# One adaLN transformer step with compressed, selected and windowed attention

A Trainium2 kernel in Tile, and a series of changes to it. Each change is traced through the code, then its result is given.

The kernel keeps 1056 columns, 1024 of a prompt and 32 of samples, as feature-major tiles and walks them in the three chunks of `CH`. Normalised activations and weights are split into an F32R `hi` and `lo` part, and each product of such a pair on the tensor engine is three matmuls accumulated in PSUM. The up projection works on pairs of weight tiles: `pair` combines `a22` and the weight sums `s1` to `s4` with prepared operands `T1` to `T4` and `B22`, and adds the products into `ua` and `ug`, whose convolved and gated result goes to `ff_d`. Long-lived tiles share 24 slots of tag `"S"`, while weights pass through the `"raw"`, `"hi"` and `"lo"` slots. Tile places the semaphores from the tiles that each instruction reads and writes, and `tc.issue_after` adds ordering edges where the code asks for them.

## The inputs

The reference program's inputs, by name, type and shape:

~~~text
x_prompt: float32 [1, 1024, 1024]
x_sample: float32 [8, 4, 1024]
cache_kv: float32 [1, 640, 128, 4, 2, 64]
state_kv_win: float32 [1, 8, 512, 2, 2, 64]
state_ffn_conv: float32 [1, 8, 2, 5632]
page_table: int32 [8, 64]
c_prompt: float32 [1, 1024]
c_sample: float32 [8, 1024]
w_ada: float32 [1, 1024, 6144]
b_ada: float32 [1, 6144]
g_norm1: float32 [1, 1024]
w_in: float32 [1, 1024, 4376]
ln_v_g: float32 [1, 512]
ln_v_b: float32 [1, 512]
w_spatial: float32 [1, 4, 128, 128]
b_spatial: float32 [1, 4, 128]
cmp_pe: float32 [1, 2, 64, 64]
cmp_w1: float32 [1, 2, 64, 64, 64]
cmp_b1: float32 [1, 2, 64]
cmp_w2: float32 [1, 2, 64, 64]
cmp_b2: float32 [1, 2, 64]
w_branch_a: float32 [1, 512, 1024]
w_branch_b: float32 [1, 512, 1024]
w_out: float32 [1, 1024, 1024]
g_norm2: float32 [1, 1024]
w_up: float32 [1, 1024, 5632]
w_conv: float32 [1, 3, 5632]
b_conv: float32 [1, 5632]
w_down: float32 [1, 2816, 1024]
g_final: float32 [1024]
~~~

## The kernel

This version passes the check below. Parts that the changes do not touch are left out, as marked.

~~~python
from contextlib import ExitStack
import concourse.bass as bass
import concourse.tile as tile
from concourse import mybir
F32 = mybir.dt.float32
F32R = mybir.dt.float32r
BF = mybir.dt.bfloat16
I32 = mybir.dt.int32
AF = mybir.ActivationFunctionType
OP = mybir.AluOpType
AX = mybir.AxisListType
PSUM = bass.MemoryType.PSUM
R = 1056
NP = 1024
CH = ((0, 384), (384, 768), (768, 1056))
HR, HB = 528, 264
EPS = 1e-6
NEG = -1e30
AHEAD = 2
S2, S3 = 4, 2
EARLY = 8
TILES = (4, 5, 1, 6, 0, 7, 2, 3)
YP = (0, 1, 3, 5, 7), (2, 5)
VD = (0, 2, 4, 6, 8)
SCALE = {1: "dppd", 2: "ppddppdd"}
THIRD = (0, 1)
class TP:
    count = 0
    def __init__(self, pool):
        self.pool = pool
    def __call__(self, shape, dt=F32, tag=None, bufs=None):
        TP.count += 1
        kw = {"name": f"t{TP.count}"}
        if tag is not None:
            kw["tag"] = tag
            kw["bufs"] = bufs
        return self.pool.tile(shape, dt, **kw)
    def release(self):
        self.pool.release()
def step_kernel(tc, A):
    nc = tc.nc
    sync, act, dve, pool, pe = nc.sync, nc.scalar, nc.vector, nc.gpsimd, nc.tensor
    def mm(out, lhsT, rhs, start, stop):
        return pe.matmul(out, lhsT, rhs, start=start, stop=stop)
    def behind(ins):
        queue = ExitStack()
        for i in ins:
            queue.enter_context(tc.issue_after(i.ins))
        return queue
    def new_pool(name, side=None):
        kw = {} if side is None else {"side": side}
        return TP(tc.alloc_tile_pool(name=name, bufs=1, reuse_waits="tile", **kw))
    dram = TP(tc.alloc_tile_pool(name="dram", bufs=1, space=bass.MemoryType.DRAM))
    def psum_pool(n):
        return TP(tc.alloc_tile_pool(name=f"psum{n}", bufs=1, reuse_waits="tile", space=PSUM))
    psum = psum_pool(0)
    def pA():
        return psum([128, 512], F32, "A", 4)
    def pT():
        return psum([128, 512], F32, "T", 2)
    def pU():
        return psum([128, 512], F32, "U", 2)
    def pD():
        return psum([128, 2, 512], F32, "D", 2)
    def pM():
        return psum([128, 512], F32, "M", 4)
    C = new_pool("consts")
    C2 = new_pool("consts2", "right")
    S = new_pool("slots")
    NS = 24
    def slot(dt=F32):
        return S([128, R], dt, "S", NS)
# ... lines 73 to 106 left out
    def part(shift, mask):
        a = tmpi([128, 1], I32)
        dve.tensor_scalar(a, pi, shift, mask, op0=OP.logical_shift_right, op1=OP.bitwise_and)
        f = tmpi([128, 1])
        dve.tensor_copy(f, a)
        return f
    def col(shift, mask, n=128):
        a = tmpi([128, n], I32)
        dve.tensor_scalar(a, ci[:, 0:n], shift, mask, op0=OP.logical_shift_right, op1=OP.bitwise_and)
        f = tmpi([128, n])
        dve.tensor_copy(f, a)
        return f
# ... lines 119 to 158 left out
    W = new_pool("weights", "right")
# ... lines 160 to 170 left out
    X = R0([128, 8, R])
    xs = [X[:, k] for k in range(8)]
    def x_load(c):
        a, b = CH[c]
        for k in (0, 4):
            sync.dma_start(X[:, k:k + 4, a:b], A["xT"][k:k + 4, :, a:b].rearrange("k p r -> p k r"))
# ... lines 177 to 188 left out
    WP = 524
    def ada_load(ch, raw, per, queue):
        tiles = []
        for p0 in range(0, 8, per):
            t = raw()
            queue.dma_start(t, A["w_ada"][ch][:, p0 * 512:(p0 + per) * 512])
            tiles.append(t)
        return tiles
    def ada_chunk(ch, tiles, per, own, bank, bank2):
        ps = bank()
        for h in range(2):
            for g in range(4):
                k = 4 * h + g
                mm(ps[32 * g:32 * g + 32], sc[:, k], tiles[k // per][:, (k % per) * 512:(k % per + 1) * 512],
                   h == 0, h == 1)
        modev = own()
        yield act.copy(modev, ps)
        pt = bank2()
        v = pt[:, 0:64].rearrange("p (f c) -> p f c", c=16)
        for f in range(4):
            mm(v[:, f, 0:9], modev[:, f * 128:(f + 1) * 128], rep[:, 0:9], True, True)
        dve.tensor_tensor(mod[:, ch * 4:ch * 4 + 4], v[:, :, 0:9],
                          bada[:, ch * 4:ch * 4 + 4, None].to_broadcast([128, 4, 9]), op=OP.add)
    def mod_scale(which, norm, f=0, n=8):
        m = C([128, n, 9])
        dve.tensor_scalar(m, mod[:, which * 8 + f:which * 8 + f + n], 1.0, None, op0=OP.add)
        dve.tensor_tensor(m, m, g123[:, norm, f:f + n, None].to_broadcast([128, n, 9]), op=OP.mult)
        return m
    def row_sums(pv, ts):
        w = ts[0].shape[1]
        for i in range(-(-w // 128)):
            n = min(128, w - 128 * i)
            for k, t in enumerate(ts):
                m = mm(pv[0:n, i:i + 1], t[:, 128 * i:128 * i + n], ones, k == 0, k == len(ts) - 1)
        return m
    def rstd_rows(acc, a, b, pv=None):
        w = b - a
        m1 = None
        if pv is None:
            pv = pT()
            m1 = row_sums(pv, [acc])
        nt = -(-w // 128)
        v = C([128, 4], F32, "rs", 3)
        dve.memset(v, 1.0)
        full = w // 128
        dve.tensor_scalar(v[:, 0:full], pv[:, 0:full], 1.0 / 1024, EPS, op0=OP.mult, op1=OP.add)
        if full < nt:
            n = w - 128 * full
            dve.tensor_scalar(v[0:n, full:nt], pv[0:n, full:nt], 1.0 / 1024, EPS, op0=OP.mult, op1=OP.add)
        y = newton_rsqrt(v, 4)
        pr = pU()
        for i in range(nt):
            n = min(128, w - 128 * i)
            m2 = pe.transpose(pr[:, 128 * i:128 * i + n], y[0:n, i:i + 1].to_broadcast([n, 128]), ident[0:n, 0:n])
        return pr[:, 0:w], m1, m2
    def newton_rsqrt(v, n):
        y = C([128, n], F32, f"rs_y{n}", 3)
# ... lines 246 to 252 left out
        return y
    def modulate(t, f, scale, shift, a, b, eng=dve):
        e = min(b, NP) - a
        act.activation(t[:, 0:e], t[:, 0:e], AF.Identity, scale=scale[:, f, 0:1], bias=shift[:, f, 0:1])
        if b > NP:
            ts = t[:, e:b - a].rearrange("p (b t) -> p b t", t=4)
            eng.tensor_tensor(ts, ts, scale[:, f, 1:9, None].to_broadcast([128, 8, 4]), op=OP.mult)
            eng.tensor_tensor(ts, ts, shift[:, f, 1:9, None].to_broadcast([128, 8, 4]), op=OP.add)
    def split(t, hi, lo):
        act.copy(hi, t)
        dve.tensor_tensor(lo, t, hi.bitcast(F32), op=OP.subtract)
    RB = R0([128, R])
    def x_stats(c):
        a, b = CH[c]
        sq = [R0([128, 384], F32, "sq", 8)[:, 0:b - a] for k in range(8)]
        for k in range(8):
            act.activation(sq[k], xs[k][:, a:b], AF.Square)
            if c != 1 and k:
                (pool if c else dve).tensor_tensor(sq[0], sq[0], sq[k], op=OP.add)
        pv = pT()
        row_sums(pv, sq if c == 1 else sq[0:1])
        act.copy(RB[:, a:b], rstd_rows(None, a, b, pv)[0])
    def x_mult(c):
        a, b = CH[c]
        for k in range(8):
            (pool if k % 3 == 2 else dve).tensor_tensor(xs[k][:, a:b], xs[k][:, a:b], RB[:, a:b], op=OP.mult)
    def wload(src, n):
        raw = W([128, WP], F32, "raw", RAWS)[:, 0:n]
        wq.dma_start(raw, src)
        hi = W([128, WP], F32R, "hi", 4)[:, 0:n]
        lo = W([128, WP], F32R, "lo", 4)[:, 0:n]
        split(raw, hi, lo)
        return hi, lo
    def rows_weights(ch):
        return [wload(A["w_rows"][ch][:, p0 * 262:(p0 + 2) * 262], 524) for p0 in range(0, 8, 2)]
    half = lambda: slot()[:, 0:1024]
    early = {ch: ada_load(ch, half, 2, sync) for ch in (0, 2, 1, 3)}
    wr = rows_weights(2)
    x_load(1)
    x_load(2)
    x_stats(0)
    x_mult(0)
    for ch in (0, 2, 1, 3):
        for _ in ada_chunk(ch, early[ch], 2, lambda: slot()[:, 0:512], pU, pT):
            pass
    ptab = C2([8, 64], I32)
    act.dma_start(ptab, A["pt"])
    dve.tensor_scalar(ptab, ptab, 0, 639, op0=OP.max, op1=OP.min)
    w1s = [slot() for _ in range(4)]
    for i in range(4):
        sync.dma_start(w1s[i][:, 0:1024], A["w1"][:, i * 8:(i + 1) * 8].rearrange("p d c -> p (d c)"))
    pec = R1([128, 32, 2])
    act.dma_start(pec, A["pe"])
    w2 = C2([128, 2, 64])
    dve.memset(w2, 0.0)
# ... lines 308 to 312 left out
    for h in range(2):
        act.dma_start(b2k[64 * h:64 * h + 64], A["b2"][0:64])
    b2v = C2([128, 2, 64])
    act.dma_start(b2v, bass.AP(tensor=A["b2"].tensor, offset=A["b2"].offset + 64, ap=[[0, 128], [0, 2], [1, 64]]))
    wq = act
    A1 = [mod_scale(1, 0, f, 4) for f in (0, 4)]
    B1 = mod[:, 0:8]
    hh = [slot(F32R) for _ in range(8)]
    hl = [slot(F32R) for _ in range(8)]
    def h_tile(k, a, b):
        t = xs[k][:, a:b]
        e = min(b, NP) - a
        if k % 3 == 1:
            act.activation(t[:, 0:e], t[:, 0:e], AF.Identity, scale=A1[k // 4][:, k % 4, 0:1], bias=B1[:, k, 0:1])
        else:
            dve.tensor_scalar(t[:, 0:e], t[:, 0:e], A1[k // 4][:, k % 4, 0:1], B1[:, k, 0:1], op0=OP.mult, op1=OP.add)
        if b > NP:
            ts = t[:, e:b - a].rearrange("p (b t) -> p b t", t=4)
            dve.tensor_tensor(ts, ts, A1[k // 4][:, k % 4, 1:9, None].to_broadcast([128, 8, 4]), op=OP.mult)
            dve.tensor_tensor(ts, ts, B1[:, k, 1:9, None].to_broadcast([128, 8, 4]), op=OP.add)
        hi = act.copy(hh[k][:, a:b], t)
        return hi, (pool if k % 3 == 2 else dve).tensor_tensor(hl[k][:, a:b], t, hh[k][:, a:b].bitcast(F32),
                                                                 op=OP.subtract)
    def weights_t(src, K):
        hi, lo = [], []
        for p0 in range(0, K, 4):
            n = min(4, K - p0)
            a, b = wload(src[:, p0 * 128:(p0 + n) * 128], n * 128)
            for i in range(n):
                hi.append(a[:, i * 128:(i + 1) * 128])
                lo.append(b[:, i * 128:(i + 1) * 128])
        return hi, lo
    def products(w, xh, xl, a, b, evac, behind=(), bank=pA):
        ps = bank()[:, 0:b - a]
        K = len(xh)
        for k in reversed(range(K)):
            with ExitStack() as queue:
                for step, ins in behind:
                    if K - 1 - k >= step:
                        queue.enter_context(tc.issue_after(ins.ins))
                mm(ps, w[0][k], xh[k][:, a:b], k == K - 1, False)
                mm(ps, w[0][k], xl[k][:, a:b], False, False)
                mm(ps, w[1][k], xh[k][:, a:b], False, k == 0)
        evac(a, b, ps)
    def dense(src, K, xh, xl, evac, load_weights=weights_t):
        w = load_weights(src, K)
        for a, b in CH:
            products(w, xh, xl, a, b, evac)
    def after(t):
        dve.tensor_copy(t[0:1, 0:1], G[0:1, 6, 12:13])
        return t
    G = C2([128, 9, 24])
    vs_new = C2([128, 256])
    dve.memset(vs_new, 0.0)
    def rows(ch, steps=[(tt, k) for tt in range(9) for k in range(8)]):
        hi, lo = [], []
        for a, b in wr:
            for i in range(2):
                hi.append(a[:, i * 262:(i + 1) * 262])
                lo.append(b[:, i * 262:(i + 1) * 262])
        banks = {}
        for tt, k in steps:
            n = 128 if tt < 8 else 32
            c0 = tt * 128
            x0 = min(c0, R - 128)
            if k == 0:
                banks[tt] = pA()[:, 0:262]
            ps = banks[tt]
            mm(ps, hh[k][:, x0:x0 + 128], hi[k], k == 0, False)
            mm(ps, hh[k][:, x0:x0 + 128], lo[k], False, False)
            mm(ps, hl[k][:, x0:x0 + 128], hi[k], False, k == 7)
            if k < 7:
                continue
            ps = ps[c0 - x0:128]
            dve.tensor_copy(G[0:n, tt, 6 * ch:6 * ch + 6], ps[:, 256:262])
            if ch < 2:
                if ch == 0 and tt in VD:
                    dve.tensor_copy(vn[tt][:, ch * 256:(ch + 1) * 256], ps[:, 0:256])
                else:
                    act.copy(vn[tt][:, ch * 256:(ch + 1) * 256], ps[:, 0:256])
                if ch == 1:
                    act.activation(vn[tt], vn[tt], AF.Gelu_apprx_tanh)
                continue
            rk = R1([128, 256], F32, "rk", 3)[0:n]
            act.copy(rk, ps[:, 0:256])
            pool.dma_start(A["o_rows"][ch - 2][c0:c0 + n], rk)
            if ch == 3:
                if tt == 8:
                    dve.tensor_copy(vs_new[0:32], rk)
                continue
            if tt < 8:
                v = rk.rearrange("p (s h e d) -> p s h e d", s=2, h=2, e=2)
                for be in range(2):
                    for dh in range(2):
                        (dve if dh else pool).tensor_copy(
                            xb[64 * dh:64 * dh + 64, :, :, 2 * tt + be, :].rearrange("p d s h -> p s h d"),
                            v[64 * be:64 * be + 64, :, :, dh, :])
    LATE = 9
    KC, VC = slot(), slot()
    kc_of = lambda b: KC[:, b * 128:(b + 1) * 128]
    vc_of = lambda b: VC[:, b * 128:(b + 1) * 128]
    def w1(d, s):
        return w1s[d // 8][:, (d % 8) * 128 + 64 * s:(d % 8) * 128 + 64 * s + 64]
# ... lines 416 to 423 left out
            def load():
                return nc.values_load_multi_w_load_instructions(
                    ptab[i // 64:i // 64 + 1, i % 64:i % 64 + 4], engines=[kind],
                    min_val=0, max_val=639, skip_runtime_bounds_check_because="the table was clamped on chip")[1]
# ... lines 428 to 439 left out
    def compress_load(n):
        b, half = n // 2, n % 2
        home = "b" if n >= LATE and n % 2 else "a"
        st = (R2B if home == "b" else PG)([128, 32, 256], F32, "st", 1)
        load_pages([(st[:, i], A["pcmp"], b * 64 + half * 32 + i) for i in range(32)], freed.get(home),
                   () if n == 5 else (1, 4, 6))
        paged[n] = st, home
    def compress(n):
        if n not in paged:
            compress_load(n)
        st, home = paged.pop(n)
        ps = pU()
        for d in range(32):
            for s in range(2):
                m = mm(ps[64 * s:64 * s + 64, 0:128], w1(d, s),
                       st[:, :, s * 128 + 4 * d:s * 128 + 4 * d + 4], d == 0, d == 31)
            if d == 0 and hidden:
                compress_end(m)
        return n, ps, home
    def compress_act(n, ps, home):
        g = PG([128, 2, 64], F32, "g", 1)
        freed[home] = act.activation(g.rearrange("p h n -> p n h"), ps[:, 0:128].rearrange("p (n h) -> p n h", h=2),
                                     AF.Gelu_apprx_tanh, bias=b1t)
        hidden.append((n, g))
    def compress_end(m=None):
        n, g = hidden.pop()
        b, half = n // 2, n % 2
        q0 = 64 * half
        pt = (pT if n >= 14 else pU)()
        with behind([m] if m else []):
            for h in range(2):
                mm(pt[64 * h:64 * h + 64, 0:64], w2[:, 0], g[:, h], True, True)
            for h in range(2):
                mm(pt[q0:q0 + 64, 64 + 64 * h:128 + 64 * h], g[:, h], w2[:, 1], True, True)
        with tc.high_priority() if n >= 14 else ExitStack():
            dve.tensor_scalar(kc_of(b)[:, 64 * half:64 * half + 64], pt[:, 0:64], b2k, None, op0=OP.add)
            dve.tensor_tensor(vc_of(b)[q0:q0 + 64], pt[q0:q0 + 64, 64:192],
                              b2v[q0:q0 + 64].rearrange("p h d -> p (h d)"), op=OP.add)
    last = []
    xc = R1([128, 32, 2, 33])
    xb = xc[:, :, :, 0:32].rearrange("p d s (n h) -> p d s n h", h=2)
    pool.tensor_copy(xc[:, :, :, 32], pec)
    for c in range(3):
        with behind(last):
            for k in range(8):
                last = h_tile(k, *CH[c])
        if c < 2:
            x_stats(c + 1)
            x_mult(c + 1)
        rows(2, [(tt, k) for h in (range(4), range(4, 8)) for tt in range(3 * c, 3 * c + 3) for k in h])
    R0.release()
    PG = new_pool("pages")
    with behind(last):
        wr = rows_weights(3)
    rows(3)
    wr = rows_weights(0)
    first = compress(0)
    kcb = C2([128, 2, 16])
    dve.memset(kcb, 0.0)
    vcb = C2([128, 4, 128])
    dve.memset(vcb, 0.0)
    ps = pU()
    for d in range(32):
        for s in range(2):
            mm(ps[64 * s:64 * s + 64, 0:33], w1(d, s), xc[:, d, s], d == 0, d == 31)
    dve.tensor_tensor(b1t, ps[:, 32:33], b1, op=OP.add)
    gp = R1([128, 32])
    act.activation(gp.rearrange("p (h n) -> p n h", h=2), ps[:, 0:32].rearrange("p (n h) -> p n h", h=2),
                   AF.Gelu_apprx_tanh, bias=b1t)
    pt = pT()
    for h in range(2):
        mm(pt[64 * h:64 * h + 64, 0:16], w2[0:64, 0], gp[0:64, 16 * h:16 * h + 16], True, True)
    for h in range(2):
        dve.tensor_scalar(kcb[64 * h:64 * h + 64, h], pt[64 * h:64 * h + 64, 0:16],
                          b2k[64 * h:64 * h + 64], None, op0=OP.add)
    pt = pT()
    mm(pt[0:32, 0:64], gp[64:128], w2[64:128, 1], True, True)
    vt = R1([32, 64])
    dve.tensor_tensor(vt, pt[0:32, 0:64], b2v[0:32, 0], op=OP.add)
    for j in range(4):
        dve.tensor_tensor(vcb[32 * j:32 * j + 32, j].rearrange("p (h d) -> p h d", h=2),
                          vt[:, None, :].to_broadcast([32, 2, 64]), hblk, op=OP.mult)
    compress_act(*first)
    R1.release()
    RV = new_pool("rv", "right")
# ... lines 525 to 527 left out
    lnb = after(RV2([128, 512], F32, "sg", 2))
    sync.dma_start(lng, bass.AP(tensor=A["ln"].tensor, offset=A["ln"].offset, ap=[[0, 128], [1, 512]]))
    sync.dma_start(lnb, bass.AP(tensor=A["ln"].tensor, offset=A["ln"].offset + 512, ap=[[0, 128], [1, 512]]))
    wspf = after(RV2([128, 512]))
    wsp = wspf.rearrange("p (g t) -> p g t", g=4)
    sync.dma_start(wsp, A["wspT"])
    pool.affine_select(out=wsp, in_=wsp, pattern=[[0, 4], [1, 128]], compare_op=OP.is_ge,
                       fill=0.0, base=0, channel_multiplier=-1)
    bspf = after(RV2([128, 512]))
    bsp = bspf.rearrange("p (g t) -> p g t", g=4)
    sync.dma_start(bsp, bass.AP(tensor=A["b_sp"].tensor, offset=A["b_sp"].offset,
                                ap=[[0, 128], [128, 4], [1, 128]]))
    wsp4 = RV2([32, 4, 4])
    for b in range(8):
        sync.dma_start(wsp4[4 * b:4 * b + 4], A["wspT"][0:4, :, 0:4])
    wsps = RV2([32, 4, 8, 4])
    for g in range(4):
        dve.tensor_tensor(wsps[:, g], wsp4[:, g, None, :].to_broadcast([32, 8, 4]),
                          tri32[0:32].rearrange("p (b t) -> p b t", t=4), op=OP.mult)
    rows(0)
    wr = rows_weights(1)
    compress_act(*compress(1))
    rows(1)
    compress_act(*compress(2))
    mv = RV2([128, 9, 2])
    dve.memset(mv, 1.0)
    for tt in range(9):
        n = 128 if tt < 8 else 32
        st = RV2([128, 6], F32, "bn", 2)[0:n]
        dve.bn_stats(st, vn[tt])
        dve.bn_aggr(mv[0:n, tt], st)
    vv = C2([128, 9])
    dve.tensor_scalar(vv, mv[:, :, 1], EPS, None, op0=OP.add)
    y = newton_rsqrt(vv, 9)
    for tt in range(9):
        n = 128 if tt < 8 else 32
        dve.tensor_scalar(vn[tt], vn[tt], mv[0:n, tt, 0:1], y[0:n, tt:tt + 1],
                          op0=OP.subtract, op1=OP.mult)
        dve.tensor_tensor(vn[tt], vn[tt], lng[0:n], op=OP.mult)
        dve.tensor_tensor(vn[tt], vn[tt], lnb[0:n], op=OP.add)
    sync.dma_start(A["o_vch"], vn[8])
    act.activation(G[:, 0:8], G[:, 0:8], AF.Tanh, scale=0.5)
    act.activation(G[0:32, 8], G[0:32, 8], AF.Tanh, scale=0.5)
# ... lines 571 to 574 left out
    def merge_gate(j, sg):
        dense(A["w_t"][10 + j], 8, hh, hl,
              lambda a, b, ps, sg=sg: act.activation(sg[:, a:b], ps, AF.Tanh, scale=0.5))
        dve.tensor_scalar(sg, sg, 0.5, 0.5, op0=OP.mult, op1=OP.add)
        stored.append(pool.dma_start(sig_d[j], sg))
        return sg
    ya_d = dram([4, 128, R])
    for j in range(4):
        u = slot()
        dense(A["w_t"][j], 8, hh, hl,
              lambda a, b, ps, u=u: act.activation(u[:, a:b], ps, AF.Gelu_apprx_tanh))
        for s in range(3):
# ... lines 587 to 608 left out
    QB = C2([128, 8, 2, 4, 4])
    dve.memset(QB, 0.0)
    k_new = C2([128, 2, 32])
    def query(j):
        q = slot()
        dense(A["w_t"][4 + j], 8, hh, hl,
              lambda a, b, ps, t=q: act.mul(t[:, a:b], ps, 0.125))
        for h in range(2):
            dve.tensor_copy(QB[64 * h:64 * h + 64, :, h, :, j],
                            q[64 * h:64 * h + 64, NP:R].rearrange("p (b t) -> p b t", t=4))
        pool.dma_start(q_d[j], q)
    kr_of = []
    def key(j):
        kr = slot()
        kr_of.append(kr)
        dense(A["w_t"][8 + j], 8, hh, hl, lambda a, b, ps, t=kr: act.copy(t[:, a:b], ps))
        dve.tensor_copy(k_new[:, j], kr[:, NP:R])
        pool.dma_start(A["o_k"][j], kr)
        if j == 1:
            for b in range(8):
                pool.dma_start(A["o_wsk"][b][:, 508:512], kr[:, NP + 4 * b:NP + 4 * b + 4])
    GR = C2([128, 2, 3])
    GS = C2([128, 8])
    MB = C2([128, 8, 32])
    YCW = C2([128, 2, 128])
    def small(w, tag, bufs):
        return C2([128, w], F32, tag, bufs)
    def blocks(gr, bank):
# ... lines 637 to 663 left out
        MA = small(128, "pa", 3)
# ... lines 665 to 715 left out
    KX = new_pool("kx", "right")
    R3 = new_pool("r3", "right")
    KH, KL = [], []
# ... lines 719 to 747 left out
    VV = [slot(), slot()]
# ... lines 749 to 761 left out
    def page_buffer():
        n = len(uses)
        uses.append(None)
        assert n < 4 or uses[n - 4] is not None
        return n, R3S([128, 4, 4, 256], F32, f"st{n % 4}", 1), uses[n - 4] if n >= 4 else None
    YS = R3([128, 8, 32])
# ... lines 768 to 902 left out
    def ada_late():
        ch = next(ada_next)
        use, st, _ = page_buffer()
        st = st.rearrange("p a b c -> p (a b c)")
        for p0 in (0, 2048):
            sync.dma_start(st[:, p0:p0 + 2048], A["w_ada"][ch][:, p0:p0 + 2048])
        part = ada_chunk(ch, [st], 8, lambda: R3([128, 544], F32, "su", 2)[:, 0:512], pM, pM)
        uses[use] = next(part)
        return part
    def v_of(kt, branch, h):
        c0 = (kt % 4) * 256 + branch * 128 + 64 * h
        return VV[kt // 4][:, c0:c0 + 64]
# ... lines 915 to 945 left out
    def span_of(i, branch):
        first = max(0, i - 4) if branch else 0
        return first, i + 1 - first
    def scores(n, branch, heads):
# ... lines 950 to 954 left out
        L = 128 * nk
# ... lines 956 to 969 left out
        P = slot()
# ... lines 971 to 982 left out
    def attend(n):
        if n >= len(units):
            return []
        i, _ = units[n]
        state[n] = R3([128, 2, 2], F32, "m4", 4), R3([128, 2, 2], F32, "s4a", 4), {}
        return [lambda b=b, hs=hs: scores(n, b, hs) for b in range(2) for hs in (((0,), (1,)) if i >= 4 else ((0, 1),))]
    def turn(n):
# ... lines 990 to 992 left out
        probs = state[n][2]
        def group(parts):
            pt = pM()
            c = 0
# ... lines 997 to 1020 left out
    def norm(n):
        i, j = units[n]
        s4 = state[n][1]
        dve.reciprocal(s4, s4)
        dve.tensor_tensor(s4, s4, G[:, i, 8:24].rearrange("p (b h g) -> p b h g", b=2, h=2)[:, :, :, j], op=OP.mult)
        f = R3([128, 256], F32, "f4", 1)
        pool.tensor_copy(f.rearrange("p (b h d) -> p b h d", b=2, h=2), s4[:, :, :, None].to_broadcast([128, 2, 2, 64]))
        state[n] += f,
# ... lines 1029 to 1047 left out
    pending = []
    def later(steps, wait):
        pending.append([wait, steps])
    def one_more():
        for p in list(pending):
# ... lines 1053 to 1070 left out
            def turning():
                turned[m] = sel_turn(m, held[m][2])
                yield from ()
# ... lines 1074 to 1089 left out
    def ya_split(j):
        a, l = slot(F32R), slot(F32R)
        split(ya[j], a, l)
        ah.append(a)
        al.append(l)
    def near_turning(gr):
        near_turn(gr)
        yield from ()
# ... lines 1098 to 1182 left out
    W = new_pool("weights3", "right")
    def raw_load(src, late=lambda t: t):
        t = late(W([128, 512], F32, "raw", 6))[:, 0:src.shape[1]]
        sync.dma_start(t, src)
        return t
    def weights(src, K, late=lambda t: t):
        w = [], []
        for k in range(0, K, 4):
            hi, lo = parts(raw_load(src[:, 128 * k:128 * min(k + 4, K)], late))
            w[0].extend(hi)
            w[1].extend(lo)
        return w
    def parts(x):
        n = x.shape[1]
        hi, lo = (W([128, 512], F32R, tag, 4)[:, 0:n] for tag in ("hi", "lo"))
        split(x, hi, lo)
        return [[t[:, c:c + 128] for c in range(0, n, 128)] for t in (hi, lo)]
# ... lines 1200 to 1213 left out
        def evac(a, b, ps, t=t, m=m):
            ins = dve.tensor_tensor(t[:, a:b], t[:, a:b], ps, op=OP.mult)
            pool.tensor_tensor(t[:, a:b], ma[m][:, a:b], t[:, a:b], op=OP.add)
            late.append(lambda: split(t[:, a:b], mh[m][:, a:b], ml[m][:, a:b]))
            if len(late) > 1:
                with tc.issue_after(ins.ins):
                    late.pop(0)()
# ... lines 1221 to 1223 left out
    def residual(x, f, gate, a, b, ps, base):
        e = min(b, NP)
        dve.scalar_tensor_tensor(x[:, a:e], ps[:, 0:e - a], gate[:, f, 0:1], base[:, a:e], op0=OP.mult, op1=OP.add)
        if b > NP:
            t = C([128, 8, 4], F32, "rt", 2)
            dve.tensor_tensor(t, ps[:, NP - a:R - a].rearrange("p (b t) -> p b t", t=4),
                              gate[:, f, 1:9, None].to_broadcast([128, 8, 4]), op=OP.mult)
            dve.tensor_tensor(x[:, NP:R].rearrange("p (b t) -> p b t", t=4),
                              base[:, NP:R].rearrange("p (b t) -> p b t", t=4), t, op=OP.add)
    def squares(acc, x, a, b, eng=dve):
        if acc is None:
            acc = N2([128, 384], F32, "acc", 2)[:, 0:b - a]
            act.activation(acc, x, AF.Square)
            return acc
        sq = N2([128, 384], F32, "sq", 2)[:, 0:b - a]
        act.activation(sq, x, AF.Square)
        eng.tensor_tensor(acc, acc, sq, op=OP.add)
        return acc
# ... lines 1242 to 1249 left out
    BS = [slot(F32R) for _ in range(8)]
    def h2_tile(k, rb, a, b, eng=dve):
        t = hr[k][:, a:b]
        dve.tensor_tensor(t, x1[k][:, a:b], rb, op=OP.mult)
        modulate(t, k, A2, B2, a, b, eng)
        e = min(b, HR)
        if e > a:
            split(hr[k][:, a:e], BS[k][:, a:e], BS[k][:, HR + a:HR + e])
# ... lines 1258 to 1276 left out
    RU = 1074
# ... lines 1278 to 1281 left out
    copied = []
    def half_products(w, x, banks, behind=()):
        steps = list(behind)
        for c in range(2):
# ... lines 1286 to 1295 left out
    def up_tile():
        up = R5B([128, RU], F32, "up", 3)
        pool.memset(up[:, 0:2], 0.0)
        return up
    def sample_of(t):
        return t[:, 1026:RU].rearrange("p (b t) -> p b t", t=6)[:, :, 2:6]
    def pieces(up, half):
        if half == 0:
            return [(up[:, 2 + HB * c:2 + HB * c + HB], c, 0, HB) for c in range(2)]
        return [(up[:, 2 + HR:2 + HR + HB], 0, 0, HB), (up[:, 2 + HR + HB:2 + NP], 1, 0, NP - HR - HB),
                (sample_of(up), 1, NP - HR - HB, 32)]
    def by4(t, n):
        return t.rearrange("p (b t) -> p b t", t=4) if n == 32 else t
    def conv(n, up):
        us = up[:, 1026:RU].rearrange("p (b t) -> p b t", t=6)
        copied.append(pool.tensor_copy(cout[:, n, 0:2], up[:, 1024:1026]))
        pool.tensor_copy(cout[:, n, 2:18].rearrange("p (b t) -> p b t", t=2), us[:, :, 4:6])
        acc = R5B([128, RU], F32, "acc", 2)
        w = RU - 2
        act.activation(acc[:, 0:w], up[:, 0:w], AF.Identity, scale=cw[:, n, 0:1], bias=cw[:, n, 3:4])
        dve.scalar_tensor_tensor(acc[:, 0:w], up[:, 1:1 + w], cw[:, n, 1:2], acc[:, 0:w], op0=OP.mult, op1=OP.add)
        dve.scalar_tensor_tensor(acc[:, 0:w], up[:, 2:2 + w], cw[:, n, 2:3], acc[:, 0:w], op0=OP.mult, op1=OP.add)
        return acc
    def first_products(j, behind=()):
        t = slot()
        for i, bank in enumerate((pA, pU)):
            X = [bank(), bank()]
            half_products([w[4 * i:4 * i + 4] for w in early[j]], BS[4 * i:4 * i + 4], X, behind[i:i + 1] if i == 0 else behind[1:])
            for c in range(2):
                act.copy(t[:, HR * i + HB * c:HR * i + HB * c + HB], X[c][:, 0:HB])
        return t
    def pair_weights(j):
        a11, a12, a21, a22 = (raw_load(A["w_up"][n][:, c:c + 512]) for n in (j, 22 + j) for c in (0, 512))
        cst = R5B([128, 2, 16], F32, "cst", 2)
        for i in range(2):
            sync.dma_start(cst[:, i], A["st_cv"][:, 22 * i + j].rearrange("p b t -> p (b t)"))
        t0, t1 = (R5B([128, RU], F32, "acc", 2) if j == 0 else slot() for _ in range(2))
        s1, s2, s3, s4 = t0[:, 0:512], t0[:, 512:1024], t1[:, 0:512], t1[:, 512:1024]
        def add_up():
            pool.tensor_tensor(s1, a21, a22, op=OP.add)
            pool.tensor_tensor(s2, s1, a11, op=OP.subtract)
            pool.tensor_tensor(s3, a11, a21, op=OP.subtract)
            pool.tensor_tensor(s4, a12, s2, op=OP.subtract)
        if j:
            add_up()
        return cst, (a11, a12, a22), (s1, s2, s3, s4), add_up
    def pair(j, cst, raws, sums, add_up, begun=None):
        (a11, a12, a22), (s1, s2, s3, s4) = raws, sums
        ua = up_tile()
        if begun is None:
            w11 = parts(a11)
            X = [pA(), pA()]
            half_products(w11, BS[0:4], X)
            p1 = ua[:, 2:2 + HR]
            for o, c, c0, n in pieces(ua, 0):
                act.copy(o, X[c][:, c0:c0 + n])
        else:
            p1 = begun
            for o, c, c0, n in pieces(ua, 0):
                dve.tensor_tensor(o, p1[:, HB * c:HB * c + n], p1[:, HR + HB * c:HR + HB * c + n], op=OP.add)
        ug = up_tile()
        for i, u in enumerate((ua, ug)):
            pool.tensor_copy(u[:, 1026:RU].rearrange("p (b t) -> p b t", t=6)[:, :, 0:2],
                             cst[:, i].rearrange("p (b t) -> p b t", t=2))
        def product(w, x, bank):
            X = [bank(), bank()]
            half_products(w, x, X)
            return X
        def add(up, half, banks, other=None):
            for o, c, c0, n in pieces(up, half):
                dve.tensor_tensor(o, by4(banks[c][:, c0:c0 + n], n), other(c, c0, n) if other else o, op=OP.add)
        def of_p1(c, c0, n):
            return by4(p1[:, HB * c + c0:HB * c + c0 + n], n)
        def of_ua(c, c0, n):
            return sample_of(ua) if n == 32 else ua[:, 2 + HR + HB * c + c0:2 + HR + HB * c + c0 + n]
        w2 = parts(s2)
        add(ua, 1, product(w2, T2, pT), of_p1)
        add(ug, 1, product(parts(s3), T3, pU), of_ua)
        Y = product(parts(a22), T4, pA)
        dve.tensor_tensor(ug[:, 2:2 + HB], Y[0][:, 0:HB], ug[:, 2 + HR:2 + HR + HB], op=OP.add)
        e = NP - HR - HB
        dve.tensor_tensor(ug[:, 2 + HB:2 + HB + e], Y[1][:, 0:e], ug[:, 2 + HR + HB:2 + NP], op=OP.add)
        dve.tensor_tensor(by4(ug[:, 2 + HB + e:2 + HR], 32), by4(Y[1][:, e:HB], 32), sample_of(ug), op=OP.add)
        Y = product(parts(s1), T1, pT)
        add(ug, 1, Y)
        add(ua, 1, Y)
        add(ua, 1, product(parts(s4), B22, pU))
        if begun is None:
            add(ua, 0, product(parts(a12), BS[4:8], pA))
        g = conv(22 + j, ug)
        a = conv(j, ua)
        act.activation(a[:, 0:RU - 2], a[:, 0:RU - 2], AF.Gelu_apprx_tanh)
        pool.tensor_tensor(a[:, 0:NP], a[:, 0:NP], g[:, 0:NP], op=OP.mult)
        sa, sg = (t[:, 1026:1026 + 48].rearrange("p (b t) -> p b t", t=6)[:, :, 0:4] for t in (a, g))
        pool.tensor_tensor(a[:, NP:R].rearrange("p (b t) -> p b t", t=4), sa, sg, op=OP.mult)
        pool.dma_start(ff_d[j], a[:, 0:R])
        return w2[1][3]
    def windows(n):
        with tc.issue_after(copied[-1].ins):
            pool.dma_start(A["o_wsk"][n][:, 0:508], A["wk"][n][:, 4:512])
            pool.dma_start(A["o_wsv"][n][0:508], A["wv"][n][4:512])
# ... lines 1397 to 1399 left out
    def turned(x, t):
        act.copy(t[:, 0:HR], x)
        dve.tensor_tensor(t[:, HR:R], x, t[:, 0:HR].bitcast(F32), op=OP.subtract)
        return t
    def sums_of(k):
        h2_tile(k, *done)
        h2_tile(4 + k, *done)
        f = slot()
        F.append((f[:, 0:HR], f[:, HR:R]))
        dve.tensor_tensor(F[k][0], b2(4 + k), b2(k), op=OP.subtract)
        dve.tensor_tensor(F[k][1], F[k][0], b1(k), op=OP.add)
        turned(F[k][1], T2[k])
    begun = [first_products(0, [(1, m1), (0, m1), (1, m2)])]
    sums_of(0)
    begun.append(first_products(1, [(0, m2), (0, m2), (0, m2)]))
    sums_of(1)
    early.append(weights(A["w_up"][2], 8))
    sums_of(2)
    begun.append(first_products(2))
    early.append(weights(A["w_up"][3], 8))
    sums_of(3)
    loaded = [pair_weights(0)]
    begun.append(first_products(3))
    loaded[0][3]()
    for k in range(4):
        turned(F[k][0], T3[k])
    for k in range(4):
        dve.tensor_tensor(b2(k), b2(k), b1(k), op=OP.subtract)
        turned(b2(k), T1[k])
    for k in range(4):
        dve.tensor_tensor(b1(4 + k), b1(4 + k), F[k][1], op=OP.subtract)
        T4.append(turned(b1(4 + k), slot(F32R)))
    for k in range(4):
        B22.append(turned(b2(4 + k), slot(F32R)))
    for j in range(22):
        if j:
            loaded.append(pair_weights(j))
        end = pair(j, *loaded[j], begun[j] if j < len(begun) else None)
        if 1 <= j < 9:
            windows(j - 1)
    pool.dma_start(A["o_conv"], cout)
    def late(t):
        if not ff[0]:
            dve.tensor_copy(t[0:1, 0:1], end.bitcast(F32)[0:1, 0:1])
        return t
    done = None
    ff = [[], [], []]
    def ff_pair(c):
        (a, b), k0 = CH[c], len(ff[c])
        w = b - a
        for k in (k0, k0 + 1):
            home = (0 if k < 6 else 1, 2 if k < 6 else 0 if k < 16 else 1, 0 if k < 6 else 1 if k < 16 else 2)[c]
            t = R6([128, 768], F32R, "ff", 16) if home == 1 else R6B([128, 768], F32R, "ff", 6) if home else slot(F32R)
            hi, lo = t[:, 0:w], t[:, 384:384 + w]
            sync.dma_start(lo.bitcast(F32), ff_d[k][:, a:b])
            split(lo.bitcast(F32), hi, lo)
            ff[c].append((hi, lo))
    def down_weights(m, k0, n):
        wd[m].extend(zip(*weights(A["w_down"][m][:, 128 * k0:128 * (k0 + n)], n, late)))
    def down(m, f, ps, k0, k1, behind=()):
        for k in range(k0, k1):
            with ExitStack() as queue:
                for step, ins in behind:
                    if k >= step:
                        queue.enter_context(tc.issue_after(ins.ins))
                mm(ps, wd[m][k][0], f[k][0], k == 0, False)
                mm(ps, wd[m][k][0], f[k][1], False, False)
                mm(ps, wd[m][k][1], f[k][0], False, k == 21)
    def y_tile(m, rb, a, b):
        if m in YP[a == CH[2][0]]:
            pool.tensor_tensor(x1[m][:, a:b], x1[m][:, a:b], rb, op=OP.mult)
        else:
            dve.scalar_tensor_tensor(x1[m][:, a:b], x1[m][:, a:b], g123[:, 2, m:m + 1], rb, op0=OP.mult, op1=OP.mult)
        (act if m % 2 and a == CH[2][0] else sync).dma_start(A["o_y"][m][:, a:b], x1[m][:, a:b])
# ... lines 1474 to 1479 left out
    R5.release()
    N2 = new_pool("n2", "right")
    R6 = new_pool("r6")
    R6B = new_pool("r6b")
    x1 = [slot() for _ in range(8)]
    done = None
    for n, (a, b) in enumerate(CH):
        if n:
            wd = {m: [] for m in range(8)}
            while len(ff[n]) < 22:
                ff_pair(n)
        acc = None
        banks = {}
        for m in range(8):
            banks[m] = pA()[:, 0:b - a]
            if n == 0 and m < 2:
                continue
            if n == 0 and m == 2:
                for k in range(0, 22, 4):
                    if k:
                        for i in range(3):
                            down_weights(i, k, min(4, 22 - k))
                    for i in range(3):
                        down(i, ff[n], banks[i], k, min(k + 4, 22))
                    for _ in range(2):
                        if len(ff[n]) < 22:
                            ff_pair(n)
                    for i in {8: (0, 1, 2), 16: (3, 4, 5, 6, 7)}.get(k, ()):
                        dve.tensor_copy(x1[i][0:1, 0:1], ff[0][-1][0].bitcast(F32)[0:1, 0:1])
                        pool.dma_start(x1[i], x1_d[i])
            else:
                for k0, nk in ((0, 8), (8, 8), (16, 6)):
                    if k0 >= len(wd[m]):
                        down_weights(m, k0, nk)
                down(m, ff[n], banks[m], 0, 22, () if not done else ((4, m1), (14, m2)) if m == 0 else ((0, m2),))
            for i in range(3) if n == 0 and m == 2 else (m,):
                residual(x1[i], i, gate2, a, b, banks.pop(i), x1[i])
                acc = squares(acc, x1[i][:, a:b], a, b)
                if i in YP[n == 2]:
                    act.activation(x1[i][:, a:b], x1[i][:, a:b], AF.Copy, scale=g123[:, 2, i:i + 1])
                if done:
                    y_tile(i, *done)
            if n < 2:
                for _ in range((0, 0, 1, 1, 2, 2, 2, 0)[m]):
                    ff_pair(n + 1)
        pr, m1, m2 = rstd_rows(acc, a, b)
        rb = N2([128, 384], F32, "t", 3)[:, 0:b - a]
        act.copy(rb, pr)
        done = (rb, a, b)
    for m in range(8):
        y_tile(m, *done)
    R6B.release()
    R6.release()
    N2.release()
    S.release()
    W.release()
    C.release()
    psum.release()
    dram.release()
def layouts(np, i):
# ... lines 1540 to 1546 left out
    w = i["w_in"][0]
    u, v, q, kv, g, z = np.split(w, [512, 1024, 1536, 2304, 2328], axis=1)
    q = q.reshape(1024, 2, 4, 64).transpose(0, 2, 1, 3).reshape(1024, 512)
    wt = np.concatenate([u, q, kv[:, 256:384], kv[:, 512:640], z], 1)
    def stat(a):
        K, M = a.shape
        return a.reshape(K // 128, 128, M // 128, 128).transpose(2, 1, 0, 3).reshape(M // 128, 128, K)
    f["w_t"] = stat(wt)
    rows = []
    data = [v[:, 0:256], v[:, 256:512], kv[:, 0:256], np.concatenate([kv[:, 384:512], kv[:, 640:768]], 1)]
    for n in range(4):
        a = np.concatenate([data[n], g[:, 6 * n:6 * n + 6]], 1)
        rows.append(a.reshape(8, 128, 262).transpose(1, 0, 2).reshape(128, 8 * 262))
    f["w_rows"] = np.stack(rows)
    f["ln"] = np.stack([i["ln_v_g"][0], i["ln_v_b"][0]])
    f["wspT"] = i["w_spatial"][0].transpose(2, 0, 1)
# ... lines 1563 to 1584 left out
_OUTS = {
# ... lines 1586 to 1588 left out
def kernel(**inputs):
# ... lines 1590 to 1595 left out
    for k, a in arrays.items():
        args[k] = nc.dram_tensor(k, a.shape, mybir.dt.from_np(a.dtype), kind="ExternalInput").ap()
    for k, s in _OUTS.items():
        args[k] = nc.dram_tensor(k, s, F32, kind="ExternalOutput").ap()
# ... lines 1600 to 1615 left out
~~~

## The check

Each version is built for the chip and then run in the instruction-level simulator with its race detector on. The run must end, and the outputs must be finite and agree with the reference within bounds. A version can fail by a data race (a PSUM bank conflict among them), a semaphore race, a deadlock, NaN or inf, wrong values, a read of memory that it has not written, or a refusal by the build. The simulator fills memory that was never written with NaN and refuses most reads of bytes that still belong to an earlier tile. Tile gives a tile its slot at its first write; tiles of one tag take their slots in the order in which the code first writes them, while other ready work may be reordered; a deadlock over slots is found when the kernel is built.

## Change 1, to the kernel above

~~~diff
--- before.py
+++ after.py
@@ -1332,10 +1332,11 @@
         t0, t1 = (R5B([128, RU], F32, "acc", 2) if j == 0 else slot() for _ in range(2))
         s1, s2, s3, s4 = t0[:, 0:512], t0[:, 512:1024], t1[:, 0:512], t1[:, 512:1024]
         def add_up():
-            pool.tensor_tensor(s1, a21, a22, op=OP.add)
-            pool.tensor_tensor(s2, s1, a11, op=OP.subtract)
-            pool.tensor_tensor(s3, a11, a21, op=OP.subtract)
-            pool.tensor_tensor(s4, a12, s2, op=OP.subtract)
+            eng = pool if j else dve
+            eng.tensor_tensor(s1, a21, a22, op=OP.add)
+            eng.tensor_tensor(s2, s1, a11, op=OP.subtract)
+            eng.tensor_tensor(s3, a11, a21, op=OP.subtract)
+            eng.tensor_tensor(s4, a12, s2, op=OP.subtract)
         if j:
             add_up()
         return cst, (a11, a12, a22), (s1, s2, s3, s4), add_up
@@ -1371,14 +1372,20 @@
         w2 = parts(s2)
         add(ua, 1, product(w2, T2, pT), of_p1)
         add(ug, 1, product(parts(s3), T3, pU), of_ua)
+        if j == 0:
+            Y5 = product(parts(s1), T1, pT)
+            add(ua, 1, Y5)
         Y = product(parts(a22), T4, pA)
         dve.tensor_tensor(ug[:, 2:2 + HB], Y[0][:, 0:HB], ug[:, 2 + HR:2 + HR + HB], op=OP.add)
         e = NP - HR - HB
         dve.tensor_tensor(ug[:, 2 + HB:2 + HB + e], Y[1][:, 0:e], ug[:, 2 + HR + HB:2 + NP], op=OP.add)
         dve.tensor_tensor(by4(ug[:, 2 + HB + e:2 + HR], 32), by4(Y[1][:, e:HB], 32), sample_of(ug), op=OP.add)
-        Y = product(parts(s1), T1, pT)
-        add(ug, 1, Y)
-        add(ua, 1, Y)
+        if j:
+            Y = product(parts(s1), T1, pT)
+            add(ug, 1, Y)
+            add(ua, 1, Y)
+        else:
+            add(ug, 1, Y5)
         add(ua, 1, product(parts(s4), B22, pU))
         if begun is None:
             add(ua, 0, product(parts(a12), BS[4:8], pA))
@@ -1409,8 +1416,10 @@
         dve.tensor_tensor(F[k][0], b2(4 + k), b2(k), op=OP.subtract)
         dve.tensor_tensor(F[k][1], F[k][0], b1(k), op=OP.add)
         turned(F[k][1], T2[k])
+    loaded = [pair_weights(0)]
     begun = [first_products(0, [(1, m1), (0, m1), (1, m2)])]
     sums_of(0)
+    loaded[0][3]()
     begun.append(first_products(1, [(0, m2), (0, m2), (0, m2)]))
     sums_of(1)
     early.append(weights(A["w_up"][2], 8))
@@ -1418,9 +1427,7 @@
     begun.append(first_products(2))
     early.append(weights(A["w_up"][3], 8))
     sums_of(3)
-    loaded = [pair_weights(0)]
     begun.append(first_products(3))
-    loaded[0][3]()
     for k in range(4):
         turned(F[k][0], T3[k])
     for k in range(4):
@@ -1511,10 +1518,14 @@
                 for k0, nk in ((0, 8), (8, 8), (16, 6)):
                     if k0 >= len(wd[m]):
                         down_weights(m, k0, nk)
-                down(m, ff[n], banks[m], 0, 22, () if not done else ((4, m1), (14, m2)) if m == 0 else ((0, m2),))
+                down(m, ff[n], banks[m], 0, 22, () if not done else ((12, m1),) if m == 0 else ((2, m2),))
             for i in range(3) if n == 0 and m == 2 else (m,):
                 residual(x1[i], i, gate2, a, b, banks.pop(i), x1[i])
-                acc = squares(acc, x1[i][:, a:b], a, b)
+                if n == 2 and i == 7:
+                    sq = N2([128, 384], F32, "sq", 2)[:, 0:b - a]
+                    act.activation(sq, x1[i][:, a:b], AF.Square)
+                else:
+                    acc = squares(acc, x1[i][:, a:b], a, b)
                 if i in YP[n == 2]:
                     act.activation(x1[i][:, a:b], x1[i][:, a:b], AF.Copy, scale=g123[:, 2, i:i + 1])
                 if done:
@@ -1522,7 +1533,12 @@
             if n < 2:
                 for _ in range((0, 0, 1, 1, 2, 2, 2, 0)[m]):
                     ff_pair(n + 1)
-        pr, m1, m2 = rstd_rows(acc, a, b)
+        if n < 2:
+            pr, m1, m2 = rstd_rows(acc, a, b)
+        else:
+            pv = pT()
+            row_sums(pv, [acc, sq])
+            pr = rstd_rows(None, a, b, pv)[0]
         rb = N2([128, 384], F32, "t", 3)[:, 0:b - a]
         act.copy(rb, pr)
         done = (rb, a, b)
~~~

The change loads and sums pair 0's weights earlier with `add_up` on `dve`, brings that pair's `s1` product forward, and reworks the last chunk's square sums and the `down` ordering steps. Two things are to be checked: whether every `"raw"` slot taken by the later `weights` calls is released by work ahead of it, and whether `Y5` reaches `ua` and `ug` once each from `pT` banks still held.

`pair_weights(0)` takes four of the six `"raw"` slots. `add_up` on `dve` needs only those loads and the two `"acc"` tiles. It is the last reader of `a11`, `a12` and `a21`, because `parts(a11)` and `parts(a12)` run only when `begun is None`; `a22` alone stays until `parts(a22)`. Each of the two `weights` calls that follow needs two slots and frees them by its own splits, whose `"hi"` and `"lo"` slots were read by `first_products(0)` and `first_products(1)`, both earlier. Every release lies ahead.

`Y5` takes both `pT` banks after `add(ua, 1, product(w2, T2, pT), of_p1)` has read them. `of_ua` is read before `add(ua, 1, Y5)`. The `a22` product uses `pA`, and no further `pT()` call precedes `add(ug, 1, Y5)`, which follows the three reads of the second half of `ug`. The other `s1` product stands under `if j:`, so each tile gets it once.

In the last chunk `acc` holds squares 0 to 6 and `sq` the eighth; `row_sums(pv, [acc, sq])` accumulates both. The `down` steps name only the preceding chunk's `m1` and `m2`.

Verdict: it passes the check.

Result: the version passed the check.

## Change 2, to the kernel above

~~~diff
--- before.py
+++ after.py
@@ -1371,6 +1371,9 @@
         w2 = parts(s2)
         add(ua, 1, product(w2, T2, pT), of_p1)
         add(ug, 1, product(parts(s3), T3, pU), of_ua)
+        if j == 0:
+            Y5 = product(parts(s1), T1, pT)
+            add(ua, 1, Y5)
         Y = product(parts(a22), T4, pA)
         dve.tensor_tensor(ug[:, 2:2 + HB], Y[0][:, 0:HB], ug[:, 2 + HR:2 + HR + HB], op=OP.add)
         e = NP - HR - HB
~~~

For pair 0 the change computes the product of `s1` and `T1` ahead of the `a22` product and adds it to the second half of `ua`. Two things are to be checked: whether the `pT` banks and `"hi"`/`"lo"` slots taken for `Y5` are free again for the products that follow, and whether the second half of `ua` receives the `s1` product exactly once.

`product(parts(s1), T1, pT)` for `Y5` takes both `pT` banks once `add(ua, 1, product(w2, T2, pT), of_p1)` has read them. Its only reader is `add(ua, 1, Y5)`, ahead of the next `pT()` call, so both banks are free again for `Y`. Each `parts` call takes one of four `"hi"` and one of four `"lo"` slots, and the matmuls of its own product, written before the next but three, release them. Banks and slots hold.

The second half of `ua` is columns 530 to 1025 and the 32 sample columns. It starts as `p1` plus the `s2` product. The new lines add the `s1` product for `j == 0`. The lines `Y = product(parts(s1), T1, pT)`, `add(ug, 1, Y)` and `add(ua, 1, Y)` stand below with no condition, so `ua` receives the same product a second time. `ug` stays right, since `of_ua` was read before the first addition.

`conv(j, ua)` copies columns 1024 and 1025 and sample columns into `cout[:, 0]`, hence into `o_conv`. The gated tile becomes `ff_d[0]`, which the `down` sums of every `m` take in, so `o_y` is wrong too.

Verdict: it gives wrong values.

Result: the version gave wrong values.

~~~text
output 0 (1, 1024, 1024): relative error 1.450e-01 (under 2e-2 is asked for); farthest at (0, 645, 94): 13.788613319396973 for -13.245540618896484
output 1 (8, 4, 1024): relative error 1.834e-01 (under 2e-2 is asked for); farthest at (3, 1, 1009): -27.183345794677734 for -12.287311553955078
output 2 (1, 1, 1024, 4, 2, 64): relative error 4.933e-07 (under 2e-2 is asked for); farthest at (0, 0, 266, 2, 1, 49): -4.09332799911499 for -4.0933332443237305
output 3 (1, 8, 4, 4, 2, 64): relative error 4.684e-07 (under 2e-2 is asked for); farthest at (0, 1, 3, 2, 0, 56): 0.009170842356979847 for 0.009167790412902832
output 4 (1, 1, 512, 2, 2, 64): relative error 4.950e-07 (under 2e-2 is asked for); farthest at (0, 0, 92, 1, 1, 37): 2.2184317111968994 for 2.218435525894165
[cut]
~~~

## Change 3, on top of change 1

This one passes the check and is taken as given; a later change starts from it.

~~~diff
--- before.py
+++ after.py
@@ -267,10 +267,10 @@
         sq = [R0([128, 384], F32, "sq", 8)[:, 0:b - a] for k in range(8)]
         for k in range(8):
             act.activation(sq[k], xs[k][:, a:b], AF.Square)
-            if c != 1 and k:
-                (pool if c else dve).tensor_tensor(sq[0], sq[0], sq[k], op=OP.add)
+            if k:
+                dve.tensor_tensor(sq[0], sq[0], sq[k], op=OP.add)
         pv = pT()
-        row_sums(pv, sq if c == 1 else sq[0:1])
+        row_sums(pv, sq[0:1])
         act.copy(RB[:, a:b], rstd_rows(None, a, b, pv)[0])
     def x_mult(c):
         a, b = CH[c]
~~~

## Change 4, on top of change 1

~~~diff
--- before.py
+++ after.py
@@ -264,13 +264,15 @@
     RB = R0([128, R])
     def x_stats(c):
         a, b = CH[c]
-        sq = [R0([128, 384], F32, "sq", 8)[:, 0:b - a] for k in range(8)]
+        sq = []
         for k in range(8):
+            sq.append(R0([128, 384], F32, "sq", 4)[:, 0:b - a])
             act.activation(sq[k], xs[k][:, a:b], AF.Square)
-            if c != 1 and k:
-                (pool if c else dve).tensor_tensor(sq[0], sq[0], sq[k], op=OP.add)
+            if k not in (0, 5):
+                t = sq[0 if k < 5 else 5]
+                (dve if k < 5 else pool).tensor_tensor(t, t, sq[k], op=OP.add)
         pv = pT()
-        row_sums(pv, sq if c == 1 else sq[0:1])
+        row_sums(pv, [sq[0], sq[5]])
         act.copy(RB[:, a:b], rstd_rows(None, a, b, pv)[0])
     def x_mult(c):
         a, b = CH[c]
@@ -289,9 +291,13 @@
     early = {ch: ada_load(ch, half, 2, sync) for ch in (0, 2, 1, 3)}
     wr = rows_weights(2)
     x_load(1)
-    x_load(2)
     x_stats(0)
     x_mult(0)
+    pairs = [slot(F32R) for _ in range(4)]
+    raws = [R0([128, 1048]) for _ in range(2)]
+    for p in range(2):
+        sync.dma_start(raws[p], A["w_rows"][3][:, 1048 * p:1048 * p + 1048])
+    x_load(2)
     for ch in (0, 2, 1, 3):
         for _ in ada_chunk(ch, early[ch], 2, lambda: slot()[:, 0:512], pU, pT):
             pass
@@ -322,6 +328,20 @@
     def h_tile(k, a, b):
         t = xs[k][:, a:b]
         e = min(b, NP) - a
+        if a:
+            A0, B0 = A1[k // 4][:, k % 4, 0:1], B1[:, k, 0:1]
+            dve.scalar_tensor_tensor(t[:, 0:e], t[:, 0:e], A0, RB[:, a:a + e], op0=OP.mult, op1=OP.mult)
+            hi, lo = hh[k][:, a:b], hl[k][:, a:b]
+            act.activation(hi[:, 0:e], t[:, 0:e], AF.Identity, bias=B0)
+            if b > NP:
+                ts, rs = (x.rearrange("p (b t) -> p b t", t=4) for x in (t[:, e:b - a], RB[:, NP:R]))
+                pool.tensor_tensor(ts, ts, rs, op=OP.mult)
+                pool.tensor_tensor(ts, ts, A1[k // 4][:, k % 4, 1:9, None].to_broadcast([128, 8, 4]), op=OP.mult)
+                pool.tensor_tensor(ts, ts, B1[:, k, 1:9, None].to_broadcast([128, 8, 4]), op=OP.add)
+                pool.tensor_copy(hi[:, e:b - a], t[:, e:b - a])
+                pool.tensor_tensor(lo[:, e:b - a], t[:, e:b - a], hi[:, e:b - a].bitcast(F32), op=OP.subtract)
+            return dve.scalar_tensor_tensor(lo[:, 0:e], t[:, 0:e], B0, hi[:, 0:e].bitcast(F32),
+                                            op0=OP.add, op1=OP.subtract)
         if k % 3 == 1:
             act.activation(t[:, 0:e], t[:, 0:e], AF.Identity, scale=A1[k // 4][:, k % 4, 0:1], bias=B1[:, k, 0:1])
         else:
@@ -330,9 +350,9 @@
             ts = t[:, e:b - a].rearrange("p (b t) -> p b t", t=4)
             dve.tensor_tensor(ts, ts, A1[k // 4][:, k % 4, 1:9, None].to_broadcast([128, 8, 4]), op=OP.mult)
             dve.tensor_tensor(ts, ts, B1[:, k, 1:9, None].to_broadcast([128, 8, 4]), op=OP.add)
-        hi = act.copy(hh[k][:, a:b], t)
-        return hi, (pool if k % 3 == 2 else dve).tensor_tensor(hl[k][:, a:b], t, hh[k][:, a:b].bitcast(F32),
-                                                                 op=OP.subtract)
+        act.copy(hh[k][:, a:b], t)
+        return (pool if k % 3 == 2 else dve).tensor_tensor(hl[k][:, a:b], t, hh[k][:, a:b].bitcast(F32),
+                                                           op=OP.subtract)
     def weights_t(src, K):
         hi, lo = [], []
         for p0 in range(0, K, 4):
@@ -364,7 +384,7 @@
     G = C2([128, 9, 24])
     vs_new = C2([128, 256])
     dve.memset(vs_new, 0.0)
-    def rows(ch, steps=[(tt, k) for tt in range(9) for k in range(8)]):
+    def rows(ch, wr, steps=[(tt, k) for tt in range(9) for k in range(8)]):
         hi, lo = [], []
         for a, b in wr:
             for i in range(2):
@@ -480,19 +500,20 @@
     xb = xc[:, :, :, 0:32].rearrange("p d s (n h) -> p d s n h", h=2)
     pool.tensor_copy(xc[:, :, :, 32], pec)
     for c in range(3):
-        with behind(last):
-            for k in range(8):
-                last = h_tile(k, *CH[c])
-        if c < 2:
-            x_stats(c + 1)
-            x_mult(c + 1)
-        rows(2, [(tt, k) for h in (range(4), range(4, 8)) for tt in range(3 * c, 3 * c + 3) for k in h])
+        for k in range(8):
+            last = h_tile(k, *CH[c])
+        with behind([] if c else [last]):
+            if c == 0:
+                for p, t in enumerate(pairs):
+                    split(raws[p // 2][:, p % 2 * 524:p % 2 * 524 + 524], t[:, 0:524], t[:, 524:1048])
+            if c < 2:
+                x_stats(c + 1)
+        for ch, w in ((2, wr), (3, [(t[:, 0:524], t[:, 524:1048]) for t in pairs])):
+            rows(ch, w, [(tt, k) for h in (range(4), range(4, 8)) for tt in range(3 * c, 3 * c + 3) for k in h])
     R0.release()
     PG = new_pool("pages")
-    with behind(last):
-        wr = rows_weights(3)
-    rows(3)
-    wr = rows_weights(0)
+    with behind([last]):
+        wr = rows_weights(0)
     first = compress(0)
     kcb = C2([128, 2, 16])
     dve.memset(kcb, 0.0)
@@ -544,10 +565,10 @@
     for g in range(4):
         dve.tensor_tensor(wsps[:, g], wsp4[:, g, None, :].to_broadcast([32, 8, 4]),
                           tri32[0:32].rearrange("p (b t) -> p b t", t=4), op=OP.mult)
-    rows(0)
+    rows(0, wr)
     wr = rows_weights(1)
     compress_act(*compress(1))
-    rows(1)
+    rows(1, wr)
     compress_act(*compress(2))
     mv = RV2([128, 9, 2])
     dve.memset(mv, 1.0)
~~~

The change halves the `"sq"` buffers, folds the `RB` multiply into `h_tile` for later chunks, and runs channel 3's `rows` beside channel 2's from weights kept in `pairs`. Two things are to be checked: whether `pairs`, `w1s`, `hh`, `hl` and other live tiles fit the 24 `"S"` slots, and whether each `"sq"` tile finds a slot while `sq[0]` and `sq[5]` are held.

`early` fills 16 slots and `ada_chunk` adds four `modev` tiles; their matmuls stand ahead of the `h_tile` calls, wait for nothing that those write, and free all 20. `w1s` then holds four slots. At `c == 0` the eight `h_tile` calls first write `hh` and `hl`, 16 slots, and the `split` calls after them first write the four `pairs`: 4 + 16 + 4 = 24. `raws` are `R0` tiles and take none. `KC` and `VC` get slots at their first write in `compress_end`, which `compress` calls only once `hidden` is filled, so not before `compress(1)`. By then the last `rows` on `pairs` stands ahead and frees four slots.

In `x_stats`, `sq[0]` to `sq[3]` fill the four `"sq"` slots. `sq[4]` to `sq[7]` follow as the `dve` additions of `sq[1]` to `sq[4]` release theirs. With `sq[0]` and `sq[5]` held, two slots still rotate. `row_sums(pv, [sq[0], sq[5]])` adds five squares and three.

`x_stats(c + 1)` reads a chunk before `h_tile` changes it, and in those chunks `h_tile` multiplies by `RB` once, on `dve` for prompt columns and on `pool` for samples.

Verdict: it passes the check.

Result: the version passed the check.

## Change 5, on top of change 4

~~~diff
--- before.py
+++ after.py
@@ -495,7 +495,6 @@
             dve.tensor_scalar(kc_of(b)[:, 64 * half:64 * half + 64], pt[:, 0:64], b2k, None, op0=OP.add)
             dve.tensor_tensor(vc_of(b)[q0:q0 + 64], pt[q0:q0 + 64, 64:192],
                               b2v[q0:q0 + 64].rearrange("p h d -> p (h d)"), op=OP.add)
-    last = []
     xc = R1([128, 32, 2, 33])
     xb = xc[:, :, :, 0:32].rearrange("p d s (n h) -> p d s n h", h=2)
     pool.tensor_copy(xc[:, :, :, 32], pec)
@@ -1539,14 +1538,10 @@
                 for k0, nk in ((0, 8), (8, 8), (16, 6)):
                     if k0 >= len(wd[m]):
                         down_weights(m, k0, nk)
-                down(m, ff[n], banks[m], 0, 22, () if not done else ((12, m1),) if m == 0 else ((2, m2),))
+                down(m, ff[n], banks[m], 0, 22, () if not done else ((4, m1), (14, m2)) if m == 0 else ((0, m2),))
             for i in range(3) if n == 0 and m == 2 else (m,):
                 residual(x1[i], i, gate2, a, b, banks.pop(i), x1[i])
-                if n == 2 and i == 7:
-                    sq = N2([128, 384], F32, "sq", 2)[:, 0:b - a]
-                    act.activation(sq, x1[i][:, a:b], AF.Square)
-                else:
-                    acc = squares(acc, x1[i][:, a:b], a, b)
+                acc = squares(acc, x1[i][:, a:b], a, b)
                 if i in YP[n == 2]:
                     act.activation(x1[i][:, a:b], x1[i][:, a:b], AF.Copy, scale=g123[:, 2, i:i + 1])
                 if done:
@@ -1554,12 +1549,7 @@
             if n < 2:
                 for _ in range((0, 0, 1, 1, 2, 2, 2, 0)[m]):
                     ff_pair(n + 1)
-        if n < 2:
-            pr, m1, m2 = rstd_rows(acc, a, b)
-        else:
-            pv = pT()
-            row_sums(pv, [acc, sq])
-            pr = rstd_rows(None, a, b, pv)[0]
+        pr, m1, m2 = rstd_rows(acc, a, b)
         rb = N2([128, 384], F32, "t", 3)[:, 0:b - a]
         act.copy(rb, pr)
         done = (rb, a, b)
~~~

The change drops the initial `last = []` and restores the earlier `down` ordering steps, the `squares` accumulation for all eight tiles, and the single `rstd_rows` call in the final loop. Two things are to be checked: whether `last` is bound before every remaining read of it, and whether the `issue_after` edges on `m1` and `m2` leave an order in which `acc` and the `pA` banks can complete.

`last = h_tile(k, *CH[c])` runs eight times in the inner loop, and `h_tile` returns an instruction on both of its paths. `behind([] if c else [last])` stands after that loop and evaluates `last` only at `c == 0`. `with behind([last])` stands after all three chunks. The name is bound before each of these reads, so the empty list is no longer read.

`done` is `None` in chunk 0, so its `down` calls carry no edges. Afterwards `m1` is the last `row_sums` matmul of the preceding chunk and `m2` its last transpose; they need that chunk's `acc`, `newton_rsqrt` and the `pT` and `pU` banks. No `down` matmul of the present chunk feeds them. For `m == 0`, steps 0 to 3 are free, 4 to 13 follow `m1`, and 14 to 21 follow `m2`; every other `m` follows `m2`. These edges close no circle.

`acc` begins with the square of tile 0 and gains seven more in every chunk, so `rstd_rows(acc, a, b)` counts eight. Two `"acc"` slots cover one chunk waiting for `m1` and the next. Each `pA` bank is released by its own `residual`, and at most three are opened together before one.

Verdict: it passes the check.

Result: the version passed the check.

## Change 6, on top of change 3

~~~diff
--- before.py
+++ after.py
@@ -1332,11 +1332,10 @@
         t0, t1 = (R5B([128, RU], F32, "acc", 2) if j == 0 else slot() for _ in range(2))
         s1, s2, s3, s4 = t0[:, 0:512], t0[:, 512:1024], t1[:, 0:512], t1[:, 512:1024]
         def add_up():
-            eng = pool if j else dve
-            eng.tensor_tensor(s1, a21, a22, op=OP.add)
-            eng.tensor_tensor(s2, s1, a11, op=OP.subtract)
-            eng.tensor_tensor(s3, a11, a21, op=OP.subtract)
-            eng.tensor_tensor(s4, a12, s2, op=OP.subtract)
+            pool.tensor_tensor(s1, a21, a22, op=OP.add)
+            pool.tensor_tensor(s2, s1, a11, op=OP.subtract)
+            pool.tensor_tensor(s3, a11, a21, op=OP.subtract)
+            pool.tensor_tensor(s4, a12, s2, op=OP.subtract)
         if j:
             add_up()
         return cst, (a11, a12, a22), (s1, s2, s3, s4), add_up
~~~

The change runs pair 0's four weight sums in `add_up` on `pool` instead of `dve`, leaving the early call site where it is. Two things are to be checked: whether `pool` reaches these sums in time to free the `"raw"` slots that the later `weights` calls need, and whether `s1` to `s4` are complete in the `"acc"` tiles before `parts` reads them in `pair`.

`raw_load` has six `"raw"` slots, and `pair_weights(0)` takes four. The `pool` sums wait for the four loads from `sync` and for the two `"acc"` tiles; `conv`, the other printed user of that tag in `R5B`, comes later. `sums_of(0)` in front of them calls `h2_tile` with its default `dve`, so its printed lines add nothing to `pool`. The `weights` call for `A["w_up"][2]` fits in the two free slots. The call for `A["w_up"][3]` takes slots that its splits or the sums release. The sums wait on neither call, so no circle forms.

`s1` and `s2` lie in `t0`, `s3` and `s4` in `t1`. `s2` reads `s1`, and `s4` reads `s2`. The Trainium skill's page "GPSIMD Engine Reference" states that each core works on its own 16 partitions, and these operands share their partitions, so each read stays with the core that wrote; what orders each read behind its write is the semaphore that Tile places for these tiles.

`parts` in `pair` reads through `split`, an `act` copy and a `dve` subtraction. Both read bytes that the `pool` sums write, so Tile makes them wait across engines. `conv` takes the `"acc"` slots only after these splits, so `s1` to `s4` are whole when read.

Verdict: it passes the check.

Result: the version passed the check.
